# A change to a kernel

A Trainium2 kernel in raw Bass. Each change is traced through the code before it is run; then its result is given, and at the end why.

## The inputs

From the reference program:

~~~python
D_MODEL = 1024
BATCH = 1
SEQ = 512
DEPTH = 1
ATTN_HEADS = 8
ATTN_HEAD_DIM = 64
ATTN_V_DIM = 2 * ATTN_HEAD_DIM
ATTN_QBLOCK = 128
LAMBDA_BASE = 0.8
LAMBDA_SCALE = 0.6
LAMBDA_DECAY = 0.3
NUM_BUCKETS = 32
MAX_DISTANCE = 128
SSM_EXPAND = 2
D_INNER = SSM_EXPAND * D_MODEL
SSM_HEAD_DIM = 64
SSM_HEADS = D_INNER // SSM_HEAD_DIM
SSM_GROUPS = 8
SSM_HEADS_PER_GROUP = SSM_HEADS // SSM_GROUPS
D_STATE = 128
CONV_WIDTH = 4
SSM_CHUNK = 128
CONV_DIM = D_INNER + 2 * SSM_GROUPS * D_STATE
N_BRANCHES = 2
N_EXPERTS = 32
TOP_K = 4
D_EXPERT = D_MODEL
SWIGLU_LIMIT = 7.0
SWIGLU_ALPHA = 1.702
MOE_BLOCK = 128
RMS_EPS = 1e-6
SSM_EPS = 1e-5
Q_COLS = ATTN_HEADS * 2 * ATTN_HEAD_DIM
K_COLS = ATTN_HEADS * 2 * ATTN_HEAD_DIM
V_COLS = ATTN_HEADS * ATTN_V_DIM
Z_COLS = D_INNER
XBC_COLS = CONV_DIM
DT_COLS = SSM_HEADS
GATE_COLS = N_BRANCHES * D_MODEL
IN_COLS = Q_COLS + K_COLS + V_COLS + Z_COLS + XBC_COLS + DT_COLS + GATE_COLS
~~~

The reference program's inputs, by name, type and shape:

~~~text
x: float32 [1, 512, 1024]
g_mix: float32 [1, 1024]
w_in: float32 [1, 1024, 11296]
q_norm_g: float32 [1, 64]
k_norm_g: float32 [1, 64]
lambda_q1: float32 [1, 64]
lambda_k1: float32 [1, 64]
lambda_q2: float32 [1, 64]
lambda_k2: float32 [1, 64]
attn_sub_g: float32 [1, 128]
rel_bias: float32 [32, 8]
w_attn_o: float32 [1, 1024, 1024]
conv_w: float32 [1, 4, 4096]
conv_b: float32 [1, 4096]
dt_bias: float32 [1, 32]
a_log: float32 [1, 32]
d_skip: float32 [1, 32]
ssm_norm_g: float32 [1, 2048]
w_ssm_o: float32 [1, 2048, 1024]
w_out: float32 [1, 1024, 1024]
g_ffn: float32 [1, 1024]
w_router: float32 [1, 1024, 32]
b_router: float32 [1, 32]
w1: float32 [1, 32, 1024, 2048]
b1: float32 [1, 32, 2048]
w2: float32 [1, 32, 1024, 1024]
b2: float32 [1, 32, 1024]
~~~

## The kernel

This version passes the check below. Parts that the changes do not touch are left out, as marked.

~~~python
import math
from contextlib import ExitStack
import numpy as np
import concourse.bass as bass
from concourse import mybir
F32 = mybir.dt.float32
F32R = mybir.dt.float32r
I32 = mybir.dt.int32
U32 = mybir.dt.uint32
ALU = mybir.AluOpType
ACT = mybir.ActivationFunctionType
AX = mybir.AxisListType.X
P = 128
D = 1024
T = 512
KT = D // P
NT = T // P
# ... lines 18 to 32 left out
CAP, CS = 112, 64
NBIG = NSM = E // 2
NPAIR = NBIG - 1
MAXQ = (T - 1 + CAP - CS) // CAP
NOV = 20
NB = E + NOV + 1
EMPTY = 4096.0
STEP = ((1, 0), (1, 1), (1, 2), (2, 0), (1, 3), (1, 4), (1, 5), (2, 1), (1, 6), (1, 7), (2, 2), (2, 3))
# ... lines 41 to 47 stand in the diff
SSM_EPS = 1e-5
LAMBDA_INIT = 0.8 - 0.6 * math.exp(0.0)
SWIGLU_LIMIT = 7.0
SWIGLU_ALPHA = 1.702
SILU_LIMIT = SWIGLU_LIMIT * SWIGLU_ALPHA / (1.0 + math.exp(-SWIGLU_LIMIT * SWIGLU_ALPHA))
# ... lines 53 to 68 left out
class Signal:
    def __init__(self, sem, per_step=1, unit=1, base=0):
        self.sem, self.per_step, self.unit = sem, per_step, unit
        self.first = base + (1 if unit == 1 else 0)
    def at(self, step, k):
        assert k > 0 or self.first or not isinstance(step, int) or step > 0
        return step * (self.per_step * self.unit) + (k * self.unit + self.first)
# ... lines 76 to 78 left out
class Again:
    def __init__(self, sem, base):
        self.sem, self.base = sem, base
    def at(self, n):
        return self.base + n
class Chain:
    def __init__(self, sem, per_step=0):
        self.sem, self.per_step, self.base, self.n = sem, per_step, 0, 0
# ... lines 87 to 92 left out
        at = self.base + self.n
# ... lines 94 to 99 left out
class Arena:
    def __init__(self, tensor, size):
        self.t, self.size, self.at = tensor, size, 0
    def reset(self, at=0):
        self.at = at
    def take(self, *shape):
        n = int(np.prod(shape))
        assert self.at + n <= self.size, ("arena", self.at + n, self.size)
        v = self.t[:, self.at:self.at + n]
        self.at += n
        if len(shape) == 2:
            v = v.rearrange("p (a b) -> p a b", a=shape[0])
        elif len(shape) == 3:
            v = v.rearrange("p (a b c) -> p a b c", a=shape[0], b=shape[1])
        return v
# ... lines 115 to 121 left out
def decoder_layer(nc, x, small, consts, onehot_rows, gffn, rel_bias, par, w_mix, w_dt, w_tail, w_rt, w1, w2, b12,
                  tok_ids, pads, out):
    with ExitStack() as ctx:
# ... lines 125 to 135 left out
        bank = [ctx.enter_context(nc.psum_tensor(f"bank{b}", [P, 512], F32)) for b in range(8)]
# ... lines 137 to 139 left out
        big = sb("big", [P, 24576])
        big_base = nc.sbuf_base - 4 * 24576
        keep = sb("keep", [P, 23552])
        keep_base = nc.sbuf_base - 4 * 23552
# ... lines 144 to 153 left out
        ident, tri, after, ones, block_ones = cn("ident"), cn("tri"), cn("after"), cn("ones"), cn("block")
# ... lines 155 to 170 left out
        aux = sb("aux", [P, 2048])
# ... lines 172 to 194 left out
        def parts(name, shape, base, at):
            return nc.alloc_sbuf_tensor_at(name, shape, F32R, offset=base + 4 * at)
# ... lines 197 to 215 left out
        consts_in, x_in, wdt_in = sem("consts_in"), [sem(f"x_in{t}") for t in range(NT)], sem("wdt_in")
        ident_in, small_in, dist_in = sem("ident_in"), sem("small_in"), sem("dist_in")
# ... lines 218 to 220 left out
        after_ready, pick_in, dtp_ready, dtp_read = sem("after_ready"), sem("pick_in"), sem("dtp_ready"), sem("dtp_read")
# ... lines 222 to 256 left out
        gffn_in, wrt_in, b12_in = Again(ident_in, 16), Again(wdt_in, 16), Again(small_in, 16)
        res_ready, wout_used, x1_ready = sem("res_ready"), sem("wout_used"), sem("x1_ready")
        x1T_ready, x1T_read, rstd_ready = Again(hT_banks, 2 * NT), Again(hT_read, 2 * NT), Again(rms_ready, NT)
        gw_ready, x1g_ready, h2_ready = Again(hlo_ready, NT), Again(hhi_ready, 2 * NT), Again(h_ready, NT)
        h2_out = [sem(f"h2_out{t}") for t in range(2)]
        logit_ready, mask_ready, pos_ready = sem("logit_ready"), sem("mask_ready"), sem("pos_ready")
        hot_ready, hot_used, table_ready, slots_ready = (sem("hot_ready"), sem("hot_used"), Again(dtp_ready, 1),
                                                         Again(dtp_read, 1))
        iota_ready, route_consts = Chain(sem("iota_ready")), sem("route_consts")
        total_ready, count_ready, order_ready, rank_ready, blocks_ready = (
            Again(dist_ready, 1), Again(cums_ready, 1), Again(dist_read, 1), Again(dt_ready, 1), Again(a_ready, 1))
        wgt_ready, wexp_ready, many_ready, halves_ready = (sem("wgt_ready"), sem("wexp_ready"), sem("many_ready"),
                                                           sem("halves_ready"))
# ... lines 270 to 275 stand in the diff
        ta_ready, ah_ready, al_ready = sig("ta_ready", 2), sig("ah_ready", 2), sig("al_ready", 2)
        sl_ready, u_ready, act_ready, yrow_ready = (sig("sl_ready", 2), sig("u_ready", 2), sig("act_ready", 2),
# ... lines 278 to 285 left out
        fin_a, fin_b = [Again(x_in[t], 32) for t in range(NT)], [Again(sem(f"fin_b{t}"), 0) for t in range(NT)]
        part_ready, sum_ready, out_done = (sem("part_ready"),
                                                   sem("sum_ready"), sem("out_done"))
        mix_hi, mix_lo = parts("mix_hi", [P, 3 * KT, T], big_base, 8192), parts("mix_lo", [P, 3 * KT, T], keep_base, 0)
        mixT = keep[:, 0:12288].rearrange("p (a n) -> p a n", a=3 * KT)
        mergedT = keep[:, 12288:16384].rearrange("p (a n) -> p a n", a=KT)
        merged_lo = parts("merged_lo", [P, KT, T], keep_base, 12288)
        merged_hi = parts("merged_hi", [P, KT, T], big_base, 20480)
        graw = keep[:, 20480:20480 + GRAW * D].rearrange("p (s n) -> p s n", s=GRAW)
        g_hi = [parts(f"g_hi{n}", [P, KT, P], keep_base, 16384 + 2 * D * n) for n in range(GSPLIT)]
        g_lo = [parts(f"g_lo{n}", [P, KT, P], keep_base, 16384 + 2 * D * n + D) for n in range(GSPLIT)]
        wout_spots = [(big_base, 2 * D * k) for k in range(6)] + [(keep_base, 16384), (keep_base, 16384 + 2 * D)]
        wout_hi = [parts(f"wout_hi{k}", [P, D], base, at) for k, (base, at) in enumerate(wout_spots)]
# ... lines 299 to 309 stand in the diff
                                                lasting.take(NT, TOPK), lasting.take(NT), lasting.take(E),
                                                lasting.take(E))
        gcol = lasting.take(KT)
# ... lines 313 to 320 stand in the diff
        id_hot, picked = rt.take(2, TOPK * E), rt.take(TOPK, E)
        iota_i, mask, before, total = rt.take(NID).bitcast(I32), rt.take(NT, E), rt.take(NT, E), rt.take(E)
# ... lines 323 to 329 stand in the diff
        ov_hot, ovid_hot, ov_by_expert = rt.take(TOPK, CAP), rt.take(TOPK, NOV + 1), rt.take(NT * TOPK, E)
        ov_shift, ov_n, ov_ce, ova, ovb, ovbase = (rt.take(E), rt.take(E), rt.take(E), rt.take(E), rt.take(E), rt.take(E))
        ovcmp, ovexp = rt.take(NOV + 1, E), rt.take(NOV + 1)
        posx, quo, rk16, ovblk, isov = (rt.take(NT * TOPK), rt.take(NT * TOPK), rt.take(NT * TOPK), rt.take(NT * TOPK),
                                         rt.take(NT * TOPK))
        mi = sb("mi", [P, NT, 8], U32)
        share = sb("share", [P, NT * TOPK])
        slots, rows = sb("slots", [CAP, NB], I32), sb("rows", [CAP, NB], I32)
# ... lines 338 to 354 stand in the diff
        x_s, a_s = small_mem.take(KT, CS), small_mem.take(4, P)
        b12_raw = keep[:, 20480:20480 + D + 512]
# ... lines 357 to 360 left out
        yb_idx, ys_idx = sb("yb_idx", [CAP, 1], I32), sb("ys_idx", [CS, 2], I32)
        ybidx_ready, ysidx_ready = (Signal(conv_ready.sem, base=HEADS * 4),
                                      Signal(silu_ready.sem, base=HEADS * 4))
        edge_ready, bias_ready = sem("edge_ready"), sem("bias_ready")
        x_rows = x.rearrange("a s d -> (a s) d")
        with nc.Block() as block:
# ... lines 367 to 375 left out
            def _(sp):
# ... lines 377 to 385 left out
                sp.dma_start(conv.rearrange("p a b -> p (a b)")[0:32, 0:HEADS], rel_bias).then_inc(dist_in, 16)
                sp.dma_start(conv[0:32, 2, 0:GL], onehot_rows).then_inc(dist_in, 16)
                sp.dma_start(dT.rearrange("p a b -> p (a b)")[:, 0:KT * SSM_H], w_dt).then_inc(wdt_in, 16)
                sp.dma_start(mraw[:, 1], w_mix[0, 1]).then_inc(piece_in[1].sem, 16)
                sp.dma_start(cst[:, P:2 * P], consts[:, P:2 * P]).then_inc(consts_in, 16)
                sp.dma_start(cst[:, 2 * P:4 * P], consts[:, 2 * P:4 * P]).then_inc(consts_in, 16)
                sp.dma_start(cst[:, 4 * P:N_CONST], consts[:, 4 * P:N_CONST]).then_inc(consts_in, 16)
                sp.dma_start(par_sb[:], par).then_inc(consts_in, 16)
                o, w = CONST["pick"]
                for n in range(2):
                    sp.dma_start(pick_rows[2 * E * n:2 * E * (n + 1)], consts[0:2 * E, o:o + w]).then_inc(pick_in, 16)
                sp.dma_start(mraw[:, 2], w_mix[0, 2]).then_inc(piece_in[2].sem, 16)
                def load(p):
                    sp.wait_ge(plo_ready.sem, plo_ready.at(0, p - MRAW + 1))
                    sp.dma_start(mraw[:, p % MRAW], w_mix[0, p]).then_inc(piece_in[p % MRAW].sem, 16)
# ... lines 401 to 423 left out
            def _(pool):
# ... lines 425 to 457 left out
            def _(act):
# ... lines 459 to 471 left out
                def high(t):
                    for half in range(2):
                        act.wait_ge(hT_read, 2 * t + half + 1)
                        r = (slice(None), slice(4 * half, 4 * half + 4), slice(t * P, (t + 1) * P))
                        act.activation(h_hi[r], hT[r], ACT.Copy).then_inc(hhi_ready, 1)
                def split(j, p):
                    act.wait_ge(piece_in[p % MRAW].sem, piece_in[p % MRAW].at(j, p // MRAW + 1))
                    apart(act, eps_ready)
                    if 3 <= p < 6:
                        act.wait_ge(proj_done.sem, proj_done.at(j, 0))
                        act.activation(vz_hi[:, (p - 3) * D:(p - 2) * D], mraw[:, p % MRAW], ACT.Copy).then_inc(
# ... lines 483 to 489 left out
                    act.activation(wm_hi[n % MSPLIT][:].rearrange("p a b -> p (a b)"), mraw[:, p % MRAW],
                                   ACT.Copy).then_inc(phi_ready.sem, 1)
# ... lines 492 to 521 left out
                act.wait_ge(consts_in, 64)
# ... lines 523 to 541 left out
                def body(i, more):
# ... lines 543 to 568 left out
                    def take_xb(u):
                        act.wait_ge(m0_ready.sem, m0_ready.at(i, u + 1))
                        act.wait_ge(xs_ready.sem, xs_ready.at(i, 0))
                        act.activation(xb[:, u], m0_b[:, 0:3 * P], ACT.Copy).then_inc(m0_read.sem, 1)
# ... lines 573 to 584 left out
                    def take_diff(u, k):
# ... lines 586 to 588 left out
                        act.activation(dT[:, 0:u + 1, u * P:(u + 1) * P], src, ACT.Copy).then_inc(m0_read.sem, 1)
                    def norm_y(u, k):
# ... lines 591 to 595 left out
                        act.activation(yn[:], ybuf, ACT.Copy, scale=st[:, 16:17]).then_inc(yn_ready.sem, 1)
                    def take_y(u, k):
                        act.wait_ge(m0_ready.sem, m0_ready.at(i, k))
                        apart(act, eps_ready)
                        for j in range(2):
                            dst = ssmT[:, bass.ds(i * 2 + j, 1), u * P:(u + 1) * P].rearrange("p a b -> p (a b)")
# ... lines 602 to 670 left out
                    else:
                        act.wait_ge(graw_in[0].sem, 16)
                        act.wait_ge(proj_done.sem, proj_done.at(i, 10))
                        act.activation(g_hi[0][:].rearrange("p a b -> p (a b)"), first_raw, ACT.Copy).then_inc(
# ... lines 675 to 679 left out
            def _(dve):
# ... lines 681 to 700 left out
                def low(t):
                    r = (slice(None), slice(None), slice(t * P, (t + 1) * P))
                    dve.wait_ge(hhi_ready, 2 * (t + 1))
                    dve.tensor_tensor(h_lo[r], hT[r], h_hi[r].bitcast(F32), ALU.subtract).then_inc(hlo_ready, 1)
                def split(j, p):
# ... lines 706 to 712 left out
                    dve.tensor_tensor(lo, mraw[:, p % MRAW], hi.bitcast(F32), ALU.subtract).then_inc(plo_ready.sem, 1)
# ... lines 714 to 766 left out
                dve.tensor_tensor(aa_lo, a_all[:], aa_hi.bitcast(F32), ALU.subtract).then_inc(after_ready, 1)
                dve.wait_ge(consts_in, 64)
# ... lines 769 to 780 left out
                def body(i, more):
# ... lines 782 to 910 left out
                    else:
                        dve.wait_ge(ghi_ready.sem, ghi_ready.at(0, 1))
                        dve.tensor_tensor(g_lo[0][:].rearrange("p a b -> p (a b)"), first_raw,
                                          g_hi[0][:].rearrange("p a b -> p (a b)").bitcast(F32),
                                          ALU.subtract).then_inc(glo_ready.sem, 1)
# ... lines 916 to 919 left out
            def _(pe):
# ... lines 921 to 932 left out
                pe.wait_ge(dist_in, 32)
# ... lines 934 to 947 left out
                def sum_dt():
                    pe.wait_ge(pick_in, 32)
# ... lines 950 to 978 left out
                pe.wait_ge(consts_in, 64)
# ... lines 980 to 1117 left out
        with nc.Block() as block:
            B_UNITS, S_UNITS, UNITS = 12 * NBIG, 12 * NSM, 12 * E
            def b_unit(j, i):
                return j * 12 + (KT + i)
            def s_unit(j, i):
                return j * 12 + i
# ... lines 1124 to 1130 stand in the diff
                    body(0)
                with eng.Fori(a, z) as j:
# ... lines 1133 to 1144 left out
            def _(sp):
# ... lines 1146 to 1157 left out
                sp.wait_ge(mlo_ready.sem, mlo_ready.at(0, KT))
                sp.dma_start(wrt_sb.rearrange("p a b -> p (a b)"), w_rt).then_inc(wrt_in.sem, 16)
# ... lines 1160 to 1187 stand in the diff
                    of, i = PLACE["S" if q < 12 else "B"][q % 12]
                    if of == "B":
                        sp.wait_ge(lo_ready, b_unit(j, i) + 1)
                    else:
                        sp.wait_ge(s_used, s_unit(j, i) + 1)
                def step(j, kind, e1, e2):
# ... lines 1194 to 1202 stand in the diff
                    step(j, "S", e_small, e_prev)
                    step(j, "B", expert(j * 2 + 2), e_small)
# ... lines 1205 to 1207 left out
                for n in range(4):
                    freed(NPAIR, "B", n)
                    load(slot_of("B", n), 2, n, e_small)
                def body_ov(o):
                    e = expert(o + E)
# ... lines 1213 to 1221 stand in the diff
                sp.wait_ge(rows_out, 1)
                for t in range(NT):
# ... lines 1224 to 1232 left out
            def _(pe):
# ... lines 1234 to 1257 left out
                def residual(t, between):
                    if t >= 2:
                        pe.wait_ge(x1_ready, 2 * (t - 1))
                    for k in range(KT):
# ... lines 1262 to 1269 left out
                        if k == KT - 1:
                            ins.then_inc(res_ready, 1)
                        elif t == NT - 1:
                            ins.then_inc(wout_used, 1)
# ... lines 1274 to 1360 left out
                def bias1_b(b):
                    pe.wait_ge(xl_ready.sem, xl_ready.at(b, 2))
                    pe.wait_ge(pickb_ready.sem, pickb_ready.at(b, 1))
                    for c in range(4):
                        r = slice(2 * E * (c % 2), 2 * E * (c % 2 + 1))
                        pe.matmul(bank[c][:], pick_b[r], bias_hl[r, (c // 2) * 512:(c // 2 + 1) * 512], start=True,
                                  stop=False)
                def bias1_s(b):
                    pe.wait_ge(xsm_ready.sem, xsm_ready.at(b, 1))
                    pe.wait_ge(picks_ready.sem, picks_ready.at(b, 1))
                    for c in range(2):
                        pe.matmul(bank[2 * c][:], pick_s[:], bias_hl[:, c * 512:(c + 1) * 512], start=True, stop=False)
                def bias2_b(b):
                    pe.wait_ge(al_ready.sem, al_ready.at(b, 2))
                    for c in range(2):
                        r = slice(2 * E * c, 2 * E * (c + 1))
                        ins = pe.matmul(bank[4 + c][:], pick_b[r], bias_hl[r, D:D + 512], start=True, stop=False)
                    return ins
                def bias2_s(b):
                    pe.wait_ge(as_ready.sem, as_ready.at(b, 1))
                    pe.wait_ge(yrow_ready.sem, yrow_ready.at(b + 1, 0))
                    pe.matmul(bank[4][:], pick_s[:], bias_hl[:, D:D + 512], start=True, stop=False)
                def gate_up_b(u, s, n):
                    pe.wait_ge(lo_ready, u + 1)
                    hi, lo = x_hi[:, n], x_lo[:, n]
                    for x_part, w_part in ((hi, w_hi), (hi, w_lo), (lo, w_hi)):
                        for c in range(4):
                            ins = pe.matmul(bank[c][:], x_part, w_part[:, s, c * 512:(c + 1) * 512], start=False,
                                            stop=n == KT - 1 and w_part is w_hi and x_part is lo)
                    ins.then_inc(b_used, 1)
                def down_b(u, s, n):
                    pe.wait_ge(lo_ready, u + 1)
                    for k in (2 * n, 2 * n + 1):
                        hi, lo = a_hi[:, k], a_lo[:, k]
                        for a_part, w_part in ((hi, w_hi), (hi, w_lo), (lo, w_hi)):
                            for c in range(2):
                                o = (k % 2) * D + c * 512
                                ins = pe.matmul(bank[4 + c][:], a_part, w_part[:, s, o:o + 512], start=False,
                                                stop=k == KT - 1 and w_part is w_hi and a_part is lo)
                    ins.then_inc(b_used, 1)
# ... lines 1401 to 1407 stand in the diff
                    for k in (2 * n, 2 * n + 1):
# ... lines 1409 to 1415 stand in the diff
                    m, n = STEP[p]
                    of, i = PLACE[kind][p]
                    if of == "B":
                        u, s = b_unit(j, i), (KT + i) % SPLIT
                        (gate_up_b if m == 1 else down_b)(u, s, n)
                    else:
                        s = slot_of(kind, p)
                        pe.wait_ge(raw_in[s], landed(j, kind, p) * 16)
# ... lines 1424 to 1434 left out
                def step_b(j):
                    bias1_b(j + 1)
                    for p in range(12):
# ... lines 1438 to 1443 left out
                        unit(j, "B", p)
# ... lines 1445 to 1449 left out
                pe.wait_ge(bias_ready, 2)
                turn_x_b(0)
                bias1_b(0)
                for n in range(KT):
                    gate_up_b(n, n % SPLIT, n)
# ... lines 1455 to 1460 left out
                for n in range(4):
                    s = slot_of("B", n)
                    pe.wait_ge(raw_in[s], landed(NPAIR, "B", n) * 16)
# ... lines 1464 to 1487 left out
            def _(act):
                def split(i, m):
                    act.wait_ge(graw_in[m % GRAW].sem, graw_in[m % GRAW].at(i, m // GRAW + 1))
                    act.activation(g_hi[m % GSPLIT][:].rearrange("p a b -> p (a b)"), graw[:, m % GRAW],
                                   ACT.Copy).then_inc(ghi_ready.sem, 1)
                def split_out(k, used):
# ... lines 1494 to 1496 left out
                    act.activation(wout_hi[k][:], graw[:, q % GRAW], ACT.Copy).then_inc(ghi_ready.sem, 1)
                def ahead(i, m):
# ... lines 1499 to 1504 left out
                    act.activation(g_hi[n % GSPLIT][:].rearrange("p a b -> p (a b)"), graw[:, n % GRAW],
                                   ACT.Copy).then_inc(ghi_ready.sem, 1)
                def split_mix(a, b):
                    for n in range(a, b):
                        act.activation(mix_hi[:, 2 * n:2 * n + 2], mixT[:, 2 * n:2 * n + 2], ACT.Copy).then_inc(
# ... lines 1510 to 1512 left out
                def body(i):
                    for j in range(2):
# ... lines 1515 to 1528 left out
                        act.activation(merged_hi[r].rearrange("p a b -> p (a b)"),
                                       mergedT[r].rearrange("p a b -> p (a b)"), ACT.Copy).then_inc(mhi_ready.sem, 1)
# ... lines 1531 to 1538 left out
                for r in (0, 2 * E):
                    act.activation(bias_hl[r:r + E, :], b12_raw[r:r + E, :], ACT.Copy).then_inc(bias_hi_ready, 1)
# ... lines 1541 to 1543 left out
                for t in range(NT):
                    act.wait_ge(x1_ready, 2 * (t + 1))
                    ms = st[:, 20 + t:21 + t]
                    ch.link(act.activation(square_out, x1_buf[:, t], ACT.Square, accum_out=ms))
# ... lines 1548 to 1551 left out
                    h2 = h2_buf[:, t % 2]
                    act.activation(h2, h2, ACT.Copy, scale=ms).then_inc(h2_ready.sem, 1)
                    act.wait_ge(h2_ready.sem, h2_ready.at(t + 1))
                    act.dma_start(h2_rows[t * P:(t + 1) * P, :], h2).then_inc(h2_out[t % 2], 16)
                ch.end()
                def split_at(u, s, r, count):
# ... lines 1558 to 1564 stand in the diff
                    split_at(b_unit(j, i), (KT + i) % SPLIT, slot_of(kind, p), landed(j, kind, p))
                def take_x_b(b):
                    for half in range(2):
                        act.wait_ge(tx_ready.sem, tx_ready.at(b, half + 1))
                        act.activation(x_hi[:, 4 * half:4 * half + 4, 0:CAP], turned(half), ACT.Copy).then_inc(
                            xh_ready.sem, 1)
                def take_x_s(b):
                    act.wait_ge(txs_ready.sem, txs_ready.at(b, 1))
                    act.activation(x_s.rearrange("p a b -> p (a b)"), bank[6][:], ACT.Copy).then_inc(xsm_ready.sem, 1)
                def silu_b(b):
                    act.wait_ge(b_used, b * 12 + KT)
                    act.wait_ge(act_ready.sem, act_ready.at(b, 0))
                    for c in range(2):
                        act.activation(s_buf[:, c], bank[c][0:CAP], ACT.Silu, scale=SWIGLU_ALPHA).then_inc(sl_ready.sem, 1)
                def silu_s(b):
                    act.wait_ge(s_used, b * 12 + KT)
                    act.wait_ge(acts_ready.sem, acts_ready.at(b, 0))
                    act.activation(s_s, bank[0][:], ACT.Silu, scale=SWIGLU_ALPHA).then_inc(sls_ready.sem, 1)
                def take_act_b(b):
                    for half in range(2):
                        act.wait_ge(ta_ready.sem, ta_ready.at(b, half + 1))
                        act.activation(a_hi[:, 4 * half:4 * half + 4, 0:CAP], turned(half), ACT.Copy).then_inc(
                            ah_ready.sem, 1)
                def take_act_s(b):
                    act.wait_ge(tas_ready.sem, tas_ready.at(b, 1))
                    act.activation(a_s.rearrange("p a b -> p (a b)"), bank[7][:], ACT.Copy).then_inc(as_ready.sem, 1)
                def take_y_b(b):
# ... lines 1592 to 1594 left out
                    for c in range(2):
                        act.activation(y_rows[:, c * 512:(c + 1) * 512], bank[4 + c][0:CAP], ACT.Copy).then_inc(
                            yrow_ready.sem, 1)
                def take_y_s(b):
# ... lines 1599 to 1601 left out
                    act.activation(y_s, bank[4][:], ACT.Copy).then_inc(yrows_ready.sem, 1)
# ... lines 1603 to 1612 left out
                def step_b(j):
                    for p in (0, 1):
                        split(j, "B", p)
                    take_act_s(j)
                    take_y_b(j)
                    for p in range(2, 12):
                        if STEP[p][0] == 1:
                            split(j, "B", p)
                    silu_b(j + 1)
                    take_x_s(j + 1)
                    split(j + 1, "S", FIRST2)
                def body(j):
# ... lines 1625 to 1636 stand in the diff
                pairs(act, body, True, False)
                step_s(NPAIR, False)
                take_act_s(NPAIR)
                take_y_b(NPAIR)
                take_y_s(NPAIR)
                def body_ov(o):
# ... lines 1643 to 1653 stand in the diff
                overflow(act, head_ov, body_ov)
            @block.vector
            def _(dve):
                def split(i, m):
# ... lines 1658 to 1663 left out
                    dve.tensor_tensor(lo, graw[:, m % GRAW], hi.bitcast(F32), ALU.subtract).then_inc(glo_ready.sem, 1)
                def split_mix(a, b):
                    for n in range(a, b):
                        r = (slice(None), slice(2 * n, 2 * n + 2))
                        dve.wait_ge(mixhi_ready, n + 1)
                        dve.tensor_tensor(mix_lo[r], mixT[r], mix_hi[r].bitcast(F32), ALU.subtract).then_inc(
# ... lines 1670 to 1672 left out
                def body(i):
                    for j in range(2):
# ... lines 1675 to 1693 left out
                        dve.tensor_tensor(merged_lo[r].rearrange("p a b -> p (a b)"), merged,
                                          merged_hi[r].rearrange("p a b -> p (a b)").bitcast(F32),
                                          ALU.subtract).then_inc(mlo_ready.sem, 1)
# ... lines 1697 to 1714 left out
                def residual(t):
                    dve.wait_ge(x_in[t], 32)
                    dve.wait_ge(res_ready, t + 1)
# ... lines 1718 to 1768 left out
                for n, r in enumerate((0, 2 * E)):
                    dve.wait_ge(bias_hi_ready, 1 + n)
                    dve.tensor_tensor(bias_hl[r + E:r + 2 * E, :], b12_raw[r:r + E, :],
                                      bias_hl[r:r + E, :].bitcast(F32), ALU.subtract).then_inc(bias_ready, 1)
# ... lines 1773 to 1792 left out
                dve.tensor_tensor(wgt, mv[:, :, 0:TOPK], mv[:, :, 0:1].to_broadcast([P, NT, TOPK]),
                                  ALU.subtract).then_inc(wgt_ready, 1)
                dve.wait_ge(rank_ready.sem, rank_ready.at(1))
                dve.tensor_copy(blk_exp[:, 0:E], bank[4][:, 192:192 + E]).then_inc(blocks_ready.sem, 1)
                dve.tensor_copy(rank, bank[4][:, 128:128 + E])
# ... lines 1798 to 1804 stand in the diff
                    split_at(b_unit(j, i), (KT + i) % SPLIT, slot_of(kind, p))
                def low(b, hi, lo, ready, done):
                    for half in range(2):
                        k = slice(4 * half, 4 * half + 4)
                        dve.wait_ge(ready.sem, ready.at(b, half + 1))
                        dve.tensor_tensor(lo[:, k, 0:CAP], turned(half), hi[:, k, 0:CAP].bitcast(F32),
                                          ALU.subtract).then_inc(done.sem, 1)
# ... lines 1812 to 1815 left out
                def swiglu_b(b):
                    dve.wait_ge(b_used, b * 12 + KT)
                    dve.wait_ge(ta_ready.sem, ta_ready.at(b, 0))
                    for c in range(2):
                        dve.tensor_scalar(u_buf[:, c], bank[2 + c][0:CAP], 1.0 + SWIGLU_LIMIT, 1.0 - SWIGLU_LIMIT,
                                          ALU.min, ALU.max).then_inc(u_ready.sem, 1)
                    for c in range(2):
                        dve.wait_ge(u_ready.sem, u_ready.at(b, c + 1))
                        dve.wait_ge(sl_ready.sem, sl_ready.at(b, c + 1))
                        dve.scalar_tensor_tensor(out=act_rows[:, c * 512:(c + 1) * 512], in0=s_buf[:, c],
                                                 scalar=SILU_LIMIT, in1=u_buf[:, c], op0=ALU.min,
                                                 op1=ALU.mult).then_inc(act_ready.sem, 1)
# ... lines 1828 to 1838 stand in the diff
                    for p in range(FIRST2, 12):
                        if STEP[p][0] == 2 and p > FIRST2:
# ... lines 1841 to 1846 left out
                def step_b(j):
                    for p in range(12):
                        if STEP[p][0] == 1:
                            split(j, "B", p)
# ... lines 1851 to 1855 left out
                def last_places():
# ... lines 1857 to 1864 left out
                    dve.tensor_scalar(halves[:, 0], slots[0:CS, 0:E], 2.0, None, ALU.mult)
                    dve.tensor_scalar(halves[:, 1], slots[0:CS, 0:E], 2.0, 1.0, ALU.mult, ALU.add).then_inc(halves_ready, 1)
                    ch.link(dve.tensor_scalar(shift, rank, float(NBIG), float(CAP - CS), ALU.is_ge, ALU.mult))
# ... lines 1868 to 1871 left out
                                                         op1=ALU.add))
                    ch.link(dve.tensor_reduce(many_f, ov, AX, ALU.add))
# ... lines 1874 to 1883 stand in the diff
                step_s(NPAIR, False)
                def body_ov(o):
# ... lines 1886 to 1896 stand in the diff
                    ch.link(dve.tensor_scalar(ov_shift, rank, float(NBIG), float(CAP - CS), ALU.is_ge, ALU.mult))
# ... lines 1898 to 1902 left out
                    src, dst = ov_n, ova
                    for s in (1, 2, 4, 8, 16):
                        ch.link(dve.tensor_copy(dst[:, 0:s], src[:, 0:s]))
                        ch.link(dve.tensor_tensor(dst[:, s:E], src[:, s:E], src[:, 0:E - s], ALU.add))
                        src, dst = dst, (ovb if dst is ova else ova)
                    ovend = src
                    ch.link(dve.tensor_tensor(ovbase, ovend, ov_n, ALU.subtract))
# ... lines 1910 to 1915 left out
                    ch.link(dve.tensor_scalar(posx, rk16, float(NBIG), float(CAP - CS), ALU.is_ge, ALU.mult))
# ... lines 1917 to 1957 left out
            def _(pool):
# ... lines 1959 to 1979 left out
                def scatter_s(b, e):
# ... lines 1981 to 1985 left out
                    for h in range(2):
                        pool.indirect_dma_start(y_half, bass.IndirectOffsetOnAxis(ap=ys_idx[:, h:h + 1], axis=0),
                                                y_s[h * CS:(h + 1) * CS, :], None, bounds_check=2 * T * TOPK - 1,
                                                oob_is_err=False).then_inc(yout_s.sem, 16)
                def gather_big(b, at):
                    if not isinstance(b, int) or b > 0:
                        pool.wait_ge(tx_ready.sem, tx_ready.at(b - 1, 2))
                    gather(0, b, at, CAP, g_idx[:, 0:1], xg, gidx_ready, gather_b)
                def gather_small(b, e):
                    if not isinstance(b, int) or b > 0:
                        pool.wait_ge(txs_ready.sem, txs_ready.at(b - 1, 1))
                    gather(1, b, e, CS, s_idx[0:CS, 0:1], xg_s, sidx_ready, gather_s)
# ... lines 1998 to 2018 left out
                    pick_small(j + 1, e_small)
                ch = iota_ready
                ch.start(pool)
                pool.wait_ge(gpiece_used.sem, gpiece_used.at(KT // 2, 0))
                for c in range(2):
                    pool.memset((xg, xg_s)[c], 0.0)
                pool.iota(iota_i[:, 0:CAP], [[1, CAP]], base=1, channel_multiplier=0)
                pool.iota(iota_i[:, NID - 1:NID], [[1, 1]], base=1, channel_multiplier=1)
                ch.link(pool.iota(iota_i[:, CAP:NID - 1], [[P * TOPK, NT], [1, TOPK]], base=1, channel_multiplier=TOPK))
                ch.link(pool.tensor_copy(yn[:, 0:NID], iota_i))
# ... lines 2029 to 2036 left out
                for t in range(NT):
# ... lines 2038 to 2040 left out
                    pool.tensor_tensor(h2_buf[:, t % 2], x1_buf[:, t], gffn_sb, ALU.mult).then_inc(x1g_ready.sem, 1)
                pool.wait_ge(res_ready, NT)
# ... lines 2043 to 2099 left out
def lay_out(i):
# ... lines 2101 to 2104 left out
    parts = {"g_mix": cols(i["g_mix"]), "qg": np.tile(i["q_norm_g"][0], 2)[:, None],
# ... lines 2106 to 2134 left out
    w1 = np.asarray(i["w1"][0]).reshape(E, KT, P, 2 * D)
# ... lines 2136 to 2154 left out
~~~

## The check

Each version is built for the chip and then run in the instruction-level simulator with its race detector on. The run must end, and the outputs must be finite and agree with the reference within bounds. A version can fail by a data race, a semaphore race, a deadlock, NaN or inf, wrong values, a read of memory that it has not written, or a refusal by the build. The simulator fills memory that was never written with NaN and refuses most reads of bytes that still belong to an earlier tile.

## Change 1, to the kernel above

~~~diff
--- before.py
+++ after.py
@@ -41,7 +41,7 @@
 FIRST2, LAST1 = STEP.index((2, 0)), STEP.index((1, 7))
 PLACE = {"S": [("S", n) if m == 1 else ("B", n) for m, n in STEP],
          "B": [("B", 4 + n) if m == 1 else ("S", KT + n) for m, n in STEP]}
-RAW, SPLIT = 6, 3
+RAW, RAW_OV, SPLIT = 8, 6, 3
 W = 2 * D
 ROWS = T + CAP
 RMS_EPS = 1e-6
@@ -270,6 +270,7 @@
         ovhot_ready, ovhot_used, ovtable_ready, over_ready = (sem("ovhot_ready"), sem("ovhot_used"),
                                                               sem("ovtable_ready"), sem("over_ready"))
         raw_in = [sem(f"raw_in{n}") for n in range(RAW)]
+        first_in = [Again(consts_in, 64), Again(pick_in, 32), Again(dist_in, 32)]
         hi_ready, lo_ready, b_used, s_used = sem("hi_ready"), sem("lo_ready"), sem("b_used"), sem("s_used")
         gather_b, gather_s = sig("gather_b", 1, 16), sig("gather_s", 1, 16)
         tx_ready, xh_ready, xl_ready = sig("tx_ready", 2), sig("xh_ready", 2), sig("xl_ready", 2)
@@ -299,11 +300,13 @@
         wout_lo = [parts(f"wout_lo{k}", [P, D], base, at + D) for k, (base, at) in enumerate(wout_spots)]
         first_raw = conv[:, 0:2].rearrange("p a b -> p (a b)")
         sg = aux[:, 2 * T:4 * T].rearrange("p (a n) -> p a n", a=2)
-        raw = big[:, 0:RAW * W].rearrange("p (s n) -> p s n", s=RAW)
+        raw_spots = [(big, 3 * W), (big, 4 * W), (big, 5 * W), (big, 0), (big, W), (big, 2 * W), (keep, 21504), (keep, 19456)]
+        raw = [t[:, at:at + W] for t, at in raw_spots]
+        first = [big[:, 6 * W + n * W:7 * W + n * W] for n in range(SPLIT)]
         x1_buf = keep[:, 0:4096].rearrange("p (a n) -> p a n", a=NT)
-        h2_buf = keep[:, 5120:7168].rearrange("p (a n) -> p a n", a=2)
-        x1T = keep[:, 7168:8192].rearrange("p (a n) -> p a n", a=KT)
-        square_out = big[:, 12288:12288 + D]
+        h2_buf = keep[:, 5632:7680].rearrange("p (a n) -> p a n", a=2)
+        x1T = keep[:, 7680:8704].rearrange("p (a n) -> p a n", a=KT)
+        square_out = big[:, 9 * W:9 * W + D]
         lasting = Arena(aux, 2048)
         gffn_sb, wrt_sb, onehot = lasting.take(D), lasting.take(KT, E), lasting.take(NT * TOPK, E)
         mv, mif, place, wgt, wsum, cnt, rank = (lasting.take(NT, 8), lasting.take(NT, TOPK), lasting.take(NT * TOPK),
@@ -313,8 +316,8 @@
         NID = CAP + NT * TOPK + 1
         slot_no, entry1, row1 = yn[:, 0:CAP], yn[:, CAP:NID - 1], yn[:, NID - 1:NID]
         key_row0, key_col0, e_col = yn[:, NID:NID + E], yn[0:E, NID + E:NID + E + 1], yn[0:E, NID + E + 1:NID + E + 2]
-        rt = Arena(keep, 9216)
-        rt.reset(8192)
+        rt = Arena(keep, 9728)
+        rt.reset(8704)
         slot_hot, lg = rt.take(2, TOPK * CAP), rt.take(NT, E)
         rt = Arena(keep, 11776)
         rt.reset(10240)
@@ -323,7 +326,7 @@
         key_row, key_col, less, more_, place_hot = (rt.take(E), rt.take(1)[0:E], rt.take(E)[0:E], rt.take(E)[0:E],
                                                     rt.take(E)[0:E])
         rank_col, block_col, blank = rt.take(1)[0:E], rt.take(1)[0:E], rt.take(E)[0:CAP]
-        rt.reset(10240)
+        rt = Arena(aux, 1024)
         shift, ov, ce, many_f = rt.take(E), rt.take(E), rt.take(E), rt.take(1)
         rt = Arena(keep, 12288)
         rt.reset(10240)
@@ -338,17 +341,17 @@
         halves = sb("halves", [CS, 2, E], I32)
         blk_exp = sb("blk_exp", [P, NB + 1], I32)
         ex = Arena(keep, 12288)
-        ex.reset(4096)
+        ex.reset(5632)
         xg, act_rows, y_rows = (ex.take(D)[0:CAP] for _ in range(3))
-        u_buf, s_buf = (ex.take(2, 512)[0:CAP] for _ in range(2))
+        u_buf, s_buf = act_rows.rearrange("p (c n) -> p c n", c=2), ex.take(2, 512)[0:CAP]
         xg_s = ex.take(D)[0:CS]
-        act_s, y_s, u_s, s_s = (ex.take(512) for _ in range(4))
+        act_s, y_s, s_s = (ex.take(512) for _ in range(3))
         fin = big[:, 0:NT * TOPK * D].rearrange("p (n d) -> p n d", n=NT * TOPK)
-        w_hi = parts("w_hi", [P, SPLIT, W], big_base, RAW * W)
-        w_lo = parts("w_lo", [P, SPLIT, W], big_base, (RAW + SPLIT) * W)
+        w_hi = parts("w_hi", [P, SPLIT, W], big_base, 9 * W)
+        w_lo = parts("w_lo", [P, SPLIT, W], big_base, 6 * W)
         x_hi, x_lo = parts("x_hi", [P, KT, P], keep_base, 12288), parts("x_lo", [P, KT, P], keep_base, 12288 + D)
         a_hi, a_lo = parts("a_hi", [P, KT, P], keep_base, 12288 + 2 * D), parts("a_lo", [P, KT, P], keep_base, 12288 + 3 * D)
-        bias_hl = parts("bias_hl", [P, D + 512], keep_base, 22016)
+        bias_hl = parts("bias_hl", [P, D + 512], keep_base, 4096)
         pick_b, pick_s = parts("pick_b", [P, P], keep_base, 17920), parts("pick_s", [P, P], keep_base, 17920 + P)
         small_mem = Arena(keep, 20480)
         small_mem.reset(17920 + 2 * P)
@@ -1124,7 +1127,11 @@
             def slot_of(kind, p):
                 return (KT + (12 if kind == "B" else 0) + p) % RAW
             def landed(j, kind, p):
-                return j * (24 // RAW) + ((KT + (12 if kind == "B" else 0) + p) // RAW + 1)
+                n = KT + (12 if kind == "B" else 0) + p
+                return j * (24 // RAW) + (n // RAW + (0 if n % RAW < SPLIT else 1))
+            def landed_ov(o, i):
+                s = i % RAW_OV
+                return o * (12 // RAW_OV) + (UNITS // RAW + i // RAW_OV + (0 if s < SPLIT else 1))
             def pairs(eng, body, peel_first, peel_last):
                 a, z = (1 if peel_first else 0), NPAIR - (1 if peel_last else 0)
                 if peel_first:
@@ -1160,28 +1167,36 @@
                 sp.dma_start(gcol, gffn[0:1, :].rearrange("a (k p) -> p (a k)", p=P),
                              allow_slow_non_contiguous=True).then_inc(wrt_in.sem, 16)
                 sp.dma_start(gffn_sb, gffn).then_inc(gffn_in.sem, 16)
+                for n in range(SPLIT):
+                    sp.dma_start(first[n], w1[0, n]).then_inc(first_in[n].sem, 16)
                 sp.wait_ge(glo_ready.sem, glo_ready.at(0, N + KT))
                 for n in range(2):
                     r = slice(2 * E * n, 2 * E * n + E)
                     sp.dma_start(b12_raw[r, :].rearrange("e (a n) -> e a n", a=3), b12.rearrange(
                         "e (a h n) -> e a h n", a=3, h=2)[:, :, n, :]).then_inc(b12_in.sem, 16)
-                for n in range(RAW):
-                    sp.wait_ge(wout_used, n + 1)
-                    sp.dma_start(raw[:, n], w1[0, n]).then_inc(raw_in[n], 16)
+                sp.wait_ge(bias_ready, 2)
+                sp.dma_start(raw[6], w1[0, 6]).then_inc(raw_in[6], 16)
+                for n in (3, 4, 5):
+                    sp.wait_ge(wout_used, n - 2)
+                    sp.dma_start(raw[n], w1[0, n]).then_inc(raw_in[n], 16)
+                sp.wait_ge(wout_used, 6)
+                sp.wait_ge(res_ready, NT)
+                sp.dma_start(raw[7], w1[0, 7]).then_inc(raw_in[7], 16)
                 def expert(b):
                     return sp.value_load(blk_exp[0:1, bass.ds(b, 1)], min_val=0, max_val=E - 1)
                 def load(s, m, n, e):
                     if m == 1:
                         src = w1[bass.ds(e, 1), n].rearrange("a p n -> (a p) n")
-                        dst = raw[:, s]
+                        dst = raw[s]
                     else:
                         src = w2[bass.ds(e, 1), 2 * n:2 * n + 2].rearrange("a k p n -> p (a k) n")
-                        dst = raw[:, s].rearrange("p (k n) -> p k n", k=2)
+                        dst = raw[s].rearrange("p (k n) -> p k n", k=2)
                     sp.dma_start(dst, src).then_inc(raw_in[s], 16)
                 def freed(j, kind, p):
                     q = p + (12 if kind == "B" else 0) - RAW
                     if q < 0 and isinstance(j, int) and j == 0:
-                        sp.wait_ge(lo_ready, KT + q + 1)
+                        if KT + q >= SPLIT:
+                            sp.wait_ge(lo_ready, KT + q + 1)
                         return
                     if q < 0:
                         j, q = j - 1, q + 24
@@ -1194,9 +1209,6 @@
                     for p, (m, n) in enumerate(STEP):
                         freed(j, kind, p)
                         load(slot_of(kind, p), m, n, e1 if m == 1 else e2)
-                for n in range(RAW, KT):
-                    sp.wait_ge(lo_ready, n - RAW + 1)
-                    load(n % RAW, 1, n, 0)
                 sp.wait_ge(blocks_ready.sem, blocks_ready.at(1))
                 def body(j):
                     e_prev, e_small = expert(j * 2), expert(j * 2 + 1)
@@ -1213,9 +1225,9 @@
                     sp.wait_ge(lo_ready, o * 12 + B_UNITS)
                     sp.wait_ge(s_used, S_UNITS)
                     for i in range(12):
-                        if i >= RAW:
-                            sp.wait_ge(lo_ready, o * 12 + (B_UNITS + i - RAW + 1))
-                        load(i % RAW, 1 if i < KT else 2, i if i < KT else i - KT, e)
+                        if i >= RAW_OV:
+                            sp.wait_ge(lo_ready, o * 12 + (B_UNITS + i - RAW_OV + 1))
+                        load(i % RAW_OV, 1 if i < KT else 2, i if i < KT else i - KT, e)
                 def head_ov():
                     sp.wait_ge(over_ready, 1)
                 overflow(sp, head_ov, body_ov)
@@ -1401,7 +1413,7 @@
                 def gate_up_s(s, n):
                     for c in range(4):
                         r = slice(CS * (c % 2), CS * (c % 2 + 1))
-                        ins = pe.matmul(bank[2 * (c // 2)][r, :], x_s[:, n], raw[:, s, c * 512:(c + 1) * 512],
+                        ins = pe.matmul(bank[2 * (c // 2)][r, :], x_s[:, n], raw[s][:, c * 512:(c + 1) * 512],
                                         start=False, stop=n == KT - 1)
                     ins.then_inc(s_used, 1)
                 def down_s(s, n):
@@ -1409,7 +1421,7 @@
                         for c in range(2):
                             o = (k % 2) * D + c * 512
                             ins = pe.matmul(bank[4][CS * c:CS * (c + 1), :],
-                                            a_s[:, k % 4, CS * (k // 4):CS * (k // 4 + 1)], raw[:, s, o:o + 512],
+                                            a_s[:, k % 4, CS * (k // 4):CS * (k // 4 + 1)], raw[s][:, o:o + 512],
                                             start=False, stop=k == KT - 1)
                     ins.then_inc(s_used, 1)
                 def unit(j, kind, p):
@@ -1558,7 +1570,7 @@
                     act.wait_ge(raw_in[r], count * 16)
                     if not isinstance(u, int) or u >= SPLIT:
                         act.wait_ge(b_used, u - SPLIT + 1)
-                    act.activation(w_hi[:, s], raw[:, r], ACT.Copy).then_inc(hi_ready, 1)
+                    act.activation(w_hi[:, s], raw[r], ACT.Copy).then_inc(hi_ready, 1)
                 def split(j, kind, p):
                     of, i = PLACE[kind][p]
                     assert of == "B"
@@ -1625,12 +1637,13 @@
                     step_s(j, True)
                     step_b(j)
                 for n in range(SPLIT):
-                    split_at(n, n, n, 1)
+                    act.wait_ge(first_in[n].sem, first_in[n].at(16))
+                    act.activation(w_hi[:, n], first[n], ACT.Copy).then_inc(hi_ready, 1)
                 act.wait_ge(wgt_ready, 1)
                 act.activation(wgt, wgt, ACT.Exp).then_inc(wexp_ready, 1)
                 take_x_b(0)
                 for n in range(SPLIT, KT):
-                    split_at(n, n % SPLIT, n % RAW, n // RAW + 1)
+                    split_at(n, n % SPLIT, n, 1)
                 silu_b(0)
                 take_x_s(0)
                 split(0, "S", FIRST2)
@@ -1643,11 +1656,11 @@
                     b = o + NBIG
                     take_x_b(b)
                     for i in range(KT):
-                        split_at(o * 12 + (B_UNITS + i), i % SPLIT, i % RAW, o * 2 + (UNITS // RAW + i // RAW + 1))
+                        split_at(o * 12 + (B_UNITS + i), i % SPLIT, i % RAW_OV, landed_ov(o, i))
                     silu_b(b)
                     take_act_b(b)
                     for i in range(KT, 12):
-                        split_at(o * 12 + (B_UNITS + i), i % SPLIT, i % RAW, o * 2 + (UNITS // RAW + i // RAW + 1))
+                        split_at(o * 12 + (B_UNITS + i), i % SPLIT, i % RAW_OV, landed_ov(o, i))
                     take_y_b(b)
                 def head_ov():
                     act.wait_ge(over_ready, 1)
@@ -1798,7 +1811,7 @@
                 ch.end()
                 def split_at(u, s, r):
                     dve.wait_ge(hi_ready, u + 1)
-                    dve.tensor_tensor(w_lo[:, s], raw[:, r], w_hi[:, s].bitcast(F32), ALU.subtract).then_inc(lo_ready, 1)
+                    dve.tensor_tensor(w_lo[:, s], raw[r], w_hi[:, s].bitcast(F32), ALU.subtract).then_inc(lo_ready, 1)
                 def split(j, kind, p):
                     of, i = PLACE[kind][p]
                     assert of == "B"
@@ -1828,11 +1841,11 @@
                 def swiglu_s(b):
                     dve.wait_ge(s_used, b * 12 + KT)
                     dve.wait_ge(tas_ready.sem, tas_ready.at(b, 0))
-                    dve.tensor_scalar(u_s, bank[2][:], 1.0 + SWIGLU_LIMIT, 1.0 - SWIGLU_LIMIT, ALU.min,
+                    dve.tensor_scalar(act_s, bank[2][:], 1.0 + SWIGLU_LIMIT, 1.0 - SWIGLU_LIMIT, ALU.min,
                                       ALU.max).then_inc(us_ready.sem, 1)
                     dve.wait_ge(us_ready.sem, us_ready.at(b, 1))
                     dve.wait_ge(sls_ready.sem, sls_ready.at(b, 1))
-                    dve.scalar_tensor_tensor(out=act_s, in0=s_s, scalar=SILU_LIMIT, in1=u_s, op0=ALU.min,
+                    dve.scalar_tensor_tensor(out=act_s, in0=s_s, scalar=SILU_LIMIT, in1=act_s, op0=ALU.min,
                                              op1=ALU.mult).then_inc(acts_ready.sem, 1)
                 def step_s(j, more):
                     take_act_b(j)
@@ -1874,10 +1887,11 @@
                     dve.tensor_copy(blk_exp[:, NB:NB + 1], many_f).then_inc(many_ready, 1)
                     ch.end()
                 for n in range(SPLIT):
-                    split_at(n, n, n)
+                    dve.wait_ge(hi_ready, n + 1)
+                    dve.tensor_tensor(w_lo[:, n], first[n], w_hi[:, n].bitcast(F32), ALU.subtract).then_inc(lo_ready, 1)
                 take_x_b(0)
                 for n in range(SPLIT, KT):
-                    split_at(n, n % SPLIT, n % RAW)
+                    split_at(n, n % SPLIT, n)
                 swiglu_b(0)
                 split(0, "S", FIRST2)
                 pairs(dve, body, True, False)
@@ -1886,11 +1900,11 @@
                     b = o + NBIG
                     take_x_b(b)
                     for i in range(KT):
-                        split_at(o * 12 + (B_UNITS + i), i % SPLIT, i % RAW)
+                        split_at(o * 12 + (B_UNITS + i), i % SPLIT, i % RAW_OV)
                     swiglu_b(b)
                     take_act_b(b)
                     for i in range(KT, 12):
-                        split_at(o * 12 + (B_UNITS + i), i % SPLIT, i % RAW)
+                        split_at(o * 12 + (B_UNITS + i), i % SPLIT, i % RAW_OV)
                 def head_ov():
                     ch.start(dve)
                     dve.wait_ge(yout_s.sem, yout_s.at(NSM, 0))
~~~

### Trace

1. Hunks in order.
- RAW goes 6 to 8; RAW_OV=6 is new.
- `first_in` reuses consts_in, pick_in and dist_in; raw_in gains two semaphores.
- raw becomes a list: slots 0-2 at big 3W, 4W, 5W; slots 3-5 at big 0, W, 2W; slot 6 at keep 21504; slot 7 at keep 19456 (W=2048). `first` is big 6W..9W.
- h2_buf moves to keep 5632, x1T to 7680, square_out to big 9W.
- slot_hot/lg move to keep 8704; shift/ov/ce/many_f to aux 0.
- ex starts at 5632; u_buf aliases act_rows; u_s goes. w_hi moves to 9W, w_lo to 6W, bias_hl to keep 4096.
- landed, landed_ov, freed, the SP prologue, raw[s] indexing, and the first three splits on ACT and DVE change.

2. Bounds. Slot 6 is 21504..23552, exactly the end of keep. ex: xg 5632, act_rows 6656, y_rows 7680, s_buf 8704, xg_s 9728, act_s 10752, y_s 11264, s_s 11776..12288, exactly the limit. slot_hot takes 2·4·112=896 and lg 128, giving 8704..9728, exact. aux takes 97 of 1024. The arena asserts hold.

3. `first` at 12288..18432 lies in mix_hi (8192..20480). Is the DMA early? SP has passed `sp.wait_ge(mlo_ready.sem, mlo_ready.at(0, KT))`. The last merged piece follows the last mixing matmul, so mix_hi is dead. The wout spots end at 6W, merged_hi starts at 10W, and square_out has left 6W. Between mix_hi and w_lo no other printed user touches those bytes.

4. Counts for `first_in`. consts_in gets four DMAs in the printed lines, 64, and block 1 waits for 64; `first_in[0].at(16)` is 80. pick_in has two DMAs (32) and dist_in two (32), so both are awaited at 48. One DMA raises each afterwards, so 16 partial increments of two DMAs cannot mix. The hidden lines could hold another user; none is printed.

5. First splits. ACT writes w_hi[n] from first[n]; DVE waits `hi_ready, n + 1` and writes w_lo[n] over first[n] at identical addresses. Element-for-element overlap with equal start is harmless: the Trainium skill's vector page warns of shifted overlaps, and a tensor_tensor has no 2-port mode. w_hi covers 9W..12W, over square_out and merged_hi. ACT reaches it after `x1_ready, 2 * (t + 1)` for t=3, hence after every residual matmul, and square_out is ACT's own, chained.

6. Raw prologue. raw[3], raw[4], raw[5] sit on wout spots 0, 1, 2 and wait wout_used 1, 2, 3: `n - 2` matches. Then wout_used 6 and res_ready NT=4 cover spots 3-5 for slots 0-2, and spot 7 (18432..20480) for raw[7]. raw[6] and raw[7] overlap b12_raw (20480..22016): `sp.wait_ge(bias_ready, 2)` follows DVE's reads, and DVE's own wait on bias_hi_ready follows ACT's. graw was finished at glo_ready N+KT. Pick and x_s/a_s end at 19200, below 19456; takes in lines 357 to 360 are not visible.

7. Could the bias_ready wait hang SP? The bias needs b12, issued just above, and no raw slot. PE's wout matmuls do not need raw either. No cycle.

8. bias_hl at keep 4096..5632 replaces mix_lo bytes. Its writers wait for b12, which SP issued after mlo_ready KT. x1_buf ends at 4096 and h2_buf and xg start at 5632, so it stays intact while experts run.

9. Landings. Unit n=3: 0+1=1. n=8 (slot 0): 1+0=1, its first raw landing. n=11 (slot 3): 1+1=2. Each pair adds 24/8=3. Total units: 8+15·24+12+4=384, i.e. 48 per slot, less one for slots 0-2. Overflow o=0: i=0 gives 48 (47+1); i=3 gives 49; i=6 gives 49; i=11 gives 50. Each o adds 2 per slot. All agree.

10. freed. j=0, S, p=0: q=-8, KT+q=0<3, no wait; slot 0 was never loaded and its wout bytes are free by step 6. p=3: q=-5, waits lo_ready 4, the unit in slot 3. p=8: q=0 names S unit 0. At j=1, p=0: q=16 names B place 4 of j=0, eight loads back. The final four B loads have q=4..7, S places. Overflow i=6 waits lo_ready B_UNITS+1, unit 0. Deeper buffering only loosens SP.

11. act_rows as u_buf: swiglu_b waits `ta_ready.at(b, 0)` before the tensor_scalar, so the previous block's turns have finished. The second op waits u_ready and writes in place. act_s in place of u_s has the tas_ready and us_ready waits. Two SBUF inputs start at partition 0.

12. The memsets now meet other buffers. xg (5632..6656) lies in h2_buf: Pool clears it, then Pool itself writes h2 after a chained tensor_copy, so they are ordered. Padding rows may keep stale h2 instead of zeros, which is finite, and each token's row is independent. xg's gather reads h2_rows and so must follow ACT's h2 stores; its waits are left out.

13. xg_s (9728..10752) lies over id_hot (10240..10496), picked (..10624) and iota_i (10624..10753). Pool memsets, then writes iota_i on the same queue, each Q7 core on its own partitions. id_hot needs entry1, so it follows iota. picked's write against the memset rests on hidden DVE lines; the memset is issued once mixing ends and picked follows logits, but no printed wait ties them. The first small gather needs slots, which come from the table matmul that reads id_hot, so the readers precede it. Stale iota integers are tiny floats, not NaN. This remains an open risk.

14. shift/ov at aux 0 lie on gffn_sb. Pool reads it for x1g; last_places has no call in the printed stretch between its definition and `pairs`, so it presumably runs inside body, after take_x_b(0). That follows tx_ready, the gather, h2_out and x1g_ready. Leaving 10240 is needed, since xg_s is live by then.

15. fin covers big 0..8W, now raw plus w_lo 0 and 1. Its loads follow `rows_out`, after the last scatter, hence after the last matmuls that read w_lo.

16. Weighing: addresses, counts and waits agree everywhere they are printed. The riskiest new access is xg_s over picked and id_hot, closed for the gather by the slots dependence but only inferred for the memset. raw[7] over wout and b12 bytes is closed by `sp.wait_ge(res_ready, NT)` and `sp.wait_ge(bias_ready, 2)`. The forecast is a pass, with a data race as the main alternative.

Verdict before the run: it passes the check (chance of passing: 75 in 100).

### Result

The version failed with a data race.

~~~text
RaceCondition: Single-core race (core 0)
WRITE(keep) without proper synchronization with prior op WRITE(keep) which is Pool instruction #174, but this WRITE is only synchronized with Pool instructions through #172.
Prior Instruction I-6986 :  PL Memset out=[dt.float32@keep_set+9728:[[23552, 64], [1, 1024]]] mode=Const constant=0 
Current Instruction I-6987 :  PL Iota out=[dt.int32@keep_set+10624:[[23552, 128], [1, 112]]] pattern=[[1, 112]] base=1 channel_multiplier=0 
~~~

## Trying a fix

The message names two Pool writes of keep: the prior one, #174, a memset of 1024 words at 9728 on 64 partitions, and the current iota of 112 words at 10624, synchronized only through #172. Change 1 moved ex to 5632, so xg_s is 9728..10752. The routing arena still starts at 10240: id_hot takes 256, picked 128, so iota_i starts at 10624, inside xg_s. No link stands between memset and iota. Step 13 saw the overlap and relied on queue order. Before, xg_s ended at 10240. A link on the memset would order the iota. Starting the arena at 10752, where xg_s ends, parts all three; its 1536 words then end at 12288.

~~~diff
--- before.py
+++ after.py
@@ -320,6 +320,6 @@
         rt.reset(8704)
         slot_hot, lg = rt.take(2, TOPK * CAP), rt.take(NT, E)
-        rt = Arena(keep, 11776)
-        rt.reset(10240)
+        rt = Arena(keep, 12288)
+        rt.reset(10752)
         id_hot, picked = rt.take(2, TOPK * E), rt.take(TOPK, E)
         iota_i, mask, before, total = rt.take(NID).bitcast(I32), rt.take(NT, E), rt.take(NT, E), rt.take(E)
~~~

The memset ends where `id_hot` now begins, and `picked` and `iota_i` lie higher, so no write of these three meets `xg_s`. The arena keeps its 1536 words, so its assert holds. The temporaries now share bytes with act_s, y_s and possibly s_s, whose first writes come after gathers that need the slots. The risks are an unseen user of 11776..12288, a late reader of a temporary there, or another race of change 1 that this one hid. Chance of passing: 72 in 100.

The patched version passed the check.

The run confirms that parting the bytes removes the fault and that nothing hidden stops the check; the patched version was not run on a chip. This is a cure in that the bytes no longer overlap: change 1 stays whole and no wait is added. For the reported pair, which a chip should run correctly in either form, it only quiets the check; whether the writes of `picked` and `id_hot` raced with the memset was not tested. It gives up the routing arena's bound below `s_s` at 11776..12288. That another engine writes `picked` and `id_hot`, and that `act_s`, `y_s` and `s_s` are first written after those gathers, was guessed at left-out lines.

## Why change 1 failed

Two writes of one Pool queue to shared bytes need a wait or an explicit drain between them in this check: by the message, queue order alone does not count. Before the change no wait stood there either. What protected the lines was the address: `xg_s` ended where the routing arena began.

On a chip this pair should be safe: both operands start at partition 0, so each Q7 core meets the same 16 partitions in both, and the Trainium skill's GPSIMD page has a core finish its share before starting the next instruction. Only the checker objects.

The trace in hindsight. Step 13 went wrong. It had the overlap, `xg_s` over `iota_i`, and closed it with "Pool memsets, then writes iota_i on the same queue, each Q7 core on its own partitions". That is an argument about the chip. It assumed without checking that the checker accepts queue order between two Pool writes. The printed code points the other way: `ch.link(pool.iota(...))` stands before `ch.link(pool.tensor_copy(yn[:, 0:NID], iota_i))`, so same-engine dependences here are chained, while the memset carries no increment and the first iota no wait.

Step 13 then called the `picked` overlap the open risk, and step 16 ranked `picked` and `id_hot` riskiest. No run tested that pair alone: the patched version moves them off `xg_s` as well. Step 16's claim that "addresses, counts and waits agree everywhere they are printed" was false: the memset and the iota are printed with no wait between them. Step 12's overlap of `xg` and `h2_buf` stands in the patched version, which passed. The sums in step 2 for the `ex` arena were right.

To carry over. When an SBUF arena is moved, list every pair of accesses by two compute instructions, on one queue or on two engines, whose bytes now overlap and of which at least one is a write, and require either an order through semaphores or a barrier between the two (on one queue an explicit drain serves too), or separate bytes; this check did not accept queue order for a Pool memset followed by an iota.
